# A change to a kernel

A Trainium2 kernel in raw Bass. Each change is traced through the code before it is run; then its result is given, and at the end why.

## The inputs

From the reference program:

~~~python
D_MODEL = 1024
BATCH = 1
SEQ = 128
DEPTH = 2
DEC_BATCH = 1
DEC_SEQ = 512
PAST_LEN = 128
GRID_W = 64
Q_BLOCK = 128
ROPE_THETA = 10000.0
DIFF_HEADS = 4
DIFF_HEAD_DIM = 64
DIFF_V_DIM = 2 * DIFF_HEAD_DIM
DIFF_QK_WIDTH = DIFF_HEADS * 2 * DIFF_HEAD_DIM
DIFF_WIDTH = DIFF_HEADS * DIFF_V_DIM
GQA_HEADS = 8
GQA_KV_HEADS = 2
GQA_HEAD_DIM = 64
GQA_GROUP = GQA_HEADS // GQA_KV_HEADS
GQA_WIDTH = GQA_HEADS * GQA_HEAD_DIM
GQA_KV_WIDTH = GQA_KV_HEADS * GQA_HEAD_DIM
FOURIER_GROUPS = 4
FOURIER_GROUP_DIM = 128
FOURIER_WIDTH = FOURIER_GROUPS * FOURIER_GROUP_DIM
N_BRANCH = 3
BRANCH_WIDTH = 512
IN_SIZES = (DIFF_QK_WIDTH, DIFF_QK_WIDTH, DIFF_WIDTH, GQA_WIDTH, GQA_KV_WIDTH, GQA_KV_WIDTH,
            FOURIER_WIDTH, N_BRANCH * D_MODEL)
IN_COLS = sum(IN_SIZES)
PEER_HEADS = 8
PEER_KEYS = 128
PEER_EXPERTS = PEER_KEYS * PEER_KEYS
PEER_QUERY_DIM = 128
PEER_HALF = PEER_QUERY_DIM // 2
PEER_TOPK = 16
PEER_CHUNK = 128
DEEPNORM_ALPHA = (2 * DEPTH) ** 0.25
def setup_inputs(seed: int = 0) -> dict:
    key = jax.random.key(seed)
    ks = jax.random.split(key, 24)
    def nrm(k, shape, scale):
        return jax.random.normal(k, shape, jnp.float32) * scale
    d = D_MODEL
    return {
        'x_prompt': nrm(ks[0], (BATCH, SEQ, d), 1.0),
        'x_sample': nrm(ks[1], (DEC_BATCH, DEC_SEQ, d), 1.0),
        'cache_diff_k': nrm(ks[2], (DEC_BATCH, DEPTH, PAST_LEN, DIFF_HEADS, 2 * DIFF_HEAD_DIM), 1.0),
        'cache_diff_v': nrm(ks[3], (DEC_BATCH, DEPTH, PAST_LEN, DIFF_HEADS, DIFF_V_DIM), 1.0),
        'cache_gqa_k': nrm(ks[4], (DEC_BATCH, DEPTH, PAST_LEN, GQA_KV_HEADS, GQA_HEAD_DIM), 1.0),
        'cache_gqa_v': nrm(ks[5], (DEC_BATCH, DEPTH, PAST_LEN, GQA_KV_HEADS, GQA_HEAD_DIM), 1.0),
        'c': nrm(ks[6], (DEC_BATCH, d), 1.0),
        'c_ctx': nrm(ks[7], (d,), 1.0),
        'w_mod': nrm(ks[8], (DEPTH, d, 6 * d), 0.5 * d ** -0.5),
        'b_mod': nrm(ks[9], (DEPTH, 6 * d), 0.01),
        'w_in': nrm(ks[10], (DEPTH, d, IN_COLS), d ** -0.5),
        'diff_lam': nrm(ks[11], (DEPTH, 4, DIFF_HEAD_DIM), 0.1),
        'diff_norm_g': 1.0 + nrm(ks[12], (DEPTH, DIFF_V_DIM), 0.01),
        'q_norm_g': 1.0 + nrm(ks[13], (DEPTH, GQA_HEAD_DIM), 0.01),
        'k_norm_g': 1.0 + nrm(ks[14], (DEPTH, GQA_HEAD_DIM), 0.01),
        'w_branch': nrm(ks[15], (DEPTH, N_BRANCH, BRANCH_WIDTH, d), DEEPNORM_BETA * BRANCH_WIDTH ** -0.5),
        'w_out': nrm(ks[16], (DEPTH, d, d), DEEPNORM_BETA * d ** -0.5),
        'ln_g': 1.0 + nrm(ks[17], (DEPTH, 2, d), 0.01),
        'ln_b': nrm(ks[18], (DEPTH, 2, d), 0.01),
        'peer_wq': nrm(ks[19], (DEPTH, d, PEER_HEADS * PEER_QUERY_DIM), d ** -0.5),
        'peer_subkeys': nrm(ks[20], (DEPTH, PEER_HEADS, 2, PEER_KEYS, PEER_HALF), PEER_HALF ** -0.5),
        'peer_u': nrm(ks[21], (DEPTH, PEER_EXPERTS, d), d ** -0.5),
        'peer_v': nrm(ks[22], (DEPTH, PEER_EXPERTS, d), DEEPNORM_BETA),
    }
def setup_inputs(seed=0):
    import zlib
    import numpy as np
    out = dict(_drawn_inputs(seed))
    spreads = {}
    factors = {'cache_diff_k': 7.599,
     'cache_diff_v': 7.265,
     'cache_gqa_k': 8.0,
     'cache_gqa_v': 8.0,
     'b_mod': 3.993,
     'diff_lam': 8.0,
     'diff_norm_g': 8.0,
     'q_norm_g': 8.0,
     'k_norm_g': 5.68}
    for name, (base, spread) in spreads.items():
        noise = np.random.default_rng([zlib.crc32(name.encode()), seed]).standard_normal(out[name].shape)
        drawn = base * np.exp(spread * noise) if base else spread * noise
        out[name] = __import__('jax').numpy.asarray(drawn.astype(out[name].dtype))
    for name, factor in factors.items():
        out[name] = (out[name] * factor).astype(out[name].dtype)
    return out
~~~

## The kernel

This version passes the check below. Parts that the changes do not touch are left out, as marked.

~~~python
from contextlib import ExitStack
from dataclasses import dataclass
import concourse.bass as bass
from concourse import mybir
from concourse.alu_op_type import AluOpType as ALU
F32 = mybir.dt.float32
F32R = mybir.dt.float32r
U32 = mybir.dt.uint32
BF16 = mybir.dt.bfloat16
ACT = mybir.ActivationFunctionType
AX = mybir.AxisListType
P = 128
D = 1024
KC = D // P
LAYERS = 2
NT = 5
T = NT * P
TILES = ((0, 1, 2), (3, 4))
FIRST = (0, 3)
COLS = (3 * P, 2 * P)
# ... lines 21 to 27 left out
RING = 4
SLOT = 2048
# ... lines 30 to 36 left out
MERGE_A, OUT_A = 37, 55
MERGE_B, WQA, MERGE_B2, OUT_B, SUB, WQB, PEER = 59, 62, 66, 81, 85, 86, 90
NB = KEYS // 2
PER_LAYER = PEER + 2 * NB
def merge_slot(group, n):
    if group == 0:
        return MERGE_A + n
    return MERGE_B + n if n < HALF else MERGE_B2 + n - HALF
def out_slot(group, k):
    return (OUT_A, OUT_B)[group] + k
POSITION = [n % RING for n in range(MERGE_A)] \
# ... lines 48 to 50 left out
FILLS = [POSITION.count(p) for p in range(RING + 1)]
# ... lines 52 to 64 left out
PAIR_STEPS = N_UNIT // 2
TILE_PAIRS = UNITS // 2
N_T = 3 * TILE_PAIRS + 6 * (PAIR_STEPS - TILE_PAIRS)
# ... lines 68 to 75 stand in the diff
NS = 2
ND = NT - NS
TD = ND * P
D0 = NS * P
# ... lines 80 to 89 left out
PHASES = 2 * NS
GB = 8
PER_TURN = 16
TURNS = P // PER_TURN
# ... lines 94 to 115 left out
def out_step(group, k):
    return (0, 4 * len(TILES[0]))[group] + len(TILES[group]) * k
# ... lines 118 to 124 stand in the diff
            return ctx.enter_context(nc.semaphore(name))
        slab_floats = 53200
# ... lines 127 to 139 left out
        sidx, _ = at("sidx", [NS, P], row_at, U32)
        sgate, _ = at("sgate", [NS, P], row_at + NS * P)
# ... lines 142 to 159 left out
        ring, o = at("ring", [RING, SLOT], o)
        ht_at = o
        hT, o = at("hT", [KC, T], o)
# ... lines 163 to 166 left out
        ring_lo, _ = at("ring_lo", [RING, SLOT], ring_at, F32R)
        hT_lo, _ = at("hT_lo", [KC, T], ht_at, F32R)
# ... lines 169 to 193 left out
        ring_4, _ = at("ring_4", [SLOT], ck_at + SLOT)
        ring_4_lo, _ = at("ring_4_lo", [SLOT], ck_at + SLOT, F32R)
        rot, _ = at("rot", [4, 1024], tmp_at)
        in_hi = [at("in_hi0", [SLOT], f_at, F32R)[0],
                 at("in_hi1", [SLOT], tmp_at + 4224, F32R)[0]]
# ... lines 199 to 203 left out
        mhi = [at("mhi0", [SLOT], z_at + 3 * D, F32R)[0], at("mhi1", [SLOT], ck_at, F32R)[0]]
        sg, t = at("sg", [2, T], tmp_at + 3840 + 2 * D)
        mtmp, t = at("mtmp", [T], t)
# ... lines 207 to 252 left out
        qT2_a, _ = at("qT2_a", [8, COLS[0]], k_at)
# ... lines 254 to 274 left out
        set_a = Picked(work_a, pairs_a, whole_a, cand16_a, sif16_a, sv_a, si_a, sif_a, idx_a, pv_a, pi_a, pif_a, pw_a, pm_a)
        set_c = Picked(work_a, pairs_a, whole_a, cand16_a, sif16_a, sv_a, si_a, sif_a, idx, pv_a, pi_a, pif_a, pw_a, pm_a)
        set_b = Picked(work, pairs, whole, cand16, sif16, sv, si, sif, idx, pv, pi, pif, pw, pm)
# ... lines 278 to 291 left out
        hT_hi, o = at("hT_hi", [KC, TD], q2_at, F32R)
# ... lines 293 to 298 left out
        ring_hi[1], o = at("ring_hi1", [SLOT], score_at, F32R)
# ... lines 300 to 324 left out
        slot_full = [sem(f"slot_full{i}") for i in range(RING + 1)]
# ... lines 326 to 374 left out
        h_hi_ready = sem("h_hi_ready")
        h_lo_ready = sem("h_lo_ready")
# ... lines 377 to 382 stand in the diff
        mT_hi_ready = sem("mT_hi_ready")
        mT_lo_ready = sem("mT_lo_ready")
        mg_full = sem("mg_full")
        sg_ready = sem("sg_ready")
        mg_done = sem("mg_done")
        out_full = sem("out_full")
# ... lines 389 to 408 left out
        hhi_ready = sem("hhi_ready")
# ... lines 410 to 430 left out
        def wait_slot(eng, l, n, extra=0):
            p = POSITION[n]
            eng.wait_ge(slot_full[p], 16 * (l * FILLS[p] + POSITION[:n].count(p) + 1 + extra))
# ... lines 434 to 438 left out
        for g in range(2):
            merges = []
            for n in range(6):
                done = 24 * g + 4 * n
                merges += [(mg_full, N_MG, done + 2), (mg_full, N_MG, done + 4), (mg_full, N_MG, done + 4)]
            outs = [(out_full, N_OUT, out_step(g, k + 1)) for k in range(4)]
            if g == 0:
                last_use += merges + outs
            else:
                last_use += merges[:HALF] + [(q_full, N_Q, 4 + k + 1) for k in range(4)] + merges[HALF:] + outs
# ... lines 449 to 461 left out
        def split_slot(group, g):
            return out_slot(group, g - 12) if g >= 12 else merge_slot(group, 3 * (g // 2) + 2 * (g % 2))
        def slot_at(n):
            return ring_4[:, :] if POSITION[n] == RING else ring[:, POSITION[n], :]
        def slot_lo_at(n):
            return ring_4_lo[:, :] if POSITION[n] == RING else ring_lo[:, POSITION[n], :]
        @block.sync
        def _(sp):
            def load(l, n):
# ... lines 471 to 478 stand in the diff
                    elif RING not in POSITION[:n] and POSITION[n] == RING:
                        sp.wait_ge(o_full, layer_at(l, N_UNIT, N_UNIT))
                    else:
# ... lines 482 to 493 stand in the diff
                                 ).then_inc(g_loaded[u], 16)
                sp.wait_ge(g_stored[0], layer_at(l, 16 * ND, 16 * ND))
                sp.wait_ge(g_early, 16 * (l + 1))
                load_g(0, 0)
                load_g(1, 1)
                sp.wait_ge(h_full, layer_at(l, 2 * NB, 2))
                sp.wait_ge(g_stored[1], layer_at(l, 16 * ND, 16 * ND))
                load(l, PEER + RING)
                with sp.Fori(0, NB // 2 - 2) as i:
                    for u in range(4):
                        b2 = u // 2
                        if u % 2 == 0:
                            sp.wait_ge(h_full, l * (2 * NB) + i * 4 + 2 * (b2 + 2))
                        else:
                            sp.wait_ge(v_full, l * NB + i * 2 + (b2 + 1))
                        sp.dma_start(ring[:, (RING + 1 + u) % RING, :],
                                     weights[bass.ds(l * PER_LAYER + i * 4 + (PEER + RING + 1 + u), 1)]
                                     .rearrange("o p f -> (o p) f")
                                     ).then_inc(slot_full[(RING + 1 + u) % RING], 16)
                        if u % 2 == 0:
                            sp.wait_ge(weighed, l * NB + i * 2 + (b2 + 1))
                            load_g(i * 2 + (2 + b2), b2)
                for s in range(2 * NB - 3, 2 * NB):
                    old = s - RING
                    if old % 2:
                        sp.wait_ge(h_full, layer_at(l, 2 * NB, 2 * ((old + 1) // 2 + 1)))
                    else:
                        sp.wait_ge(v_full, layer_at(l, NB, old // 2))
                    load(l, PEER + s)
                    if s < 2 * NB - 1:
                        b = s - (2 * NB - 3) + NB - 2
                        sp.wait_ge(weighed, layer_at(l, NB, b - 1))
                        load_g(b, b % 2)
            sp.wait_ge(layer_done, LAYERS)
            sp.dma_start(y.rearrange("t p d -> p t d"), x[:, :, :]).then_inc(y_stored, 16)
            sp.wait_ge(y_stored, 16)
        @block.gpsimd
        def _(pool):
# ... lines 532 to 534 left out
            for l in range(LAYERS):
# ... lines 536 to 542 left out
                pool.dma_start(one(x_wait).rearrange("o t p d -> p (o t) d"), x[:, :, :]).then_inc(x_away, 16)
                for k in range(N_IN):
                    p = POSITION[IN_SLOT[k]]
# ... lines 546 to 548 left out
                pool.wait_ge(blk_ready, layer_at(l, N_BLK, 2))
                pool.dma_start(one(new_gk).rearrange("o p n -> (o p) n"), zk[:, 0, :]).then_inc(kv_stored, 16)
                pool.wait_ge(z_ready, layer_at(l, N_Z, 5 * 9))
# ... lines 552 to 571 stand in the diff
                    if n == GB // 2:
                        pool.wait_ge(g_stored[1], layer_at(l, 16 * ND, 16 * ND))
                    if n >= GB:
# ... lines 575 to 580 left out
                for phase in range(PHASES):
                    if phase % 2 == 0:
                        pool.wait_ge(sidx_ready, layer_at(l, NS, phase // 2 + 1))
# ... lines 584 to 591 left out
        def _(pe):
# ... lines 593 to 599 left out
            with pe.Fori(0, LAYERS) as l:
                def three(out, a_hi, a_lo, b_hi, b_lo, first, final):
                    mm(out, a_hi, b_hi, start=first, stop=False)
                    mm(out, a_hi, b_lo, start=False, stop=False)
                    return mm(out, a_lo, b_hi, start=False, stop=final)
# ... lines 605 to 623 left out
                def ln_turn(part, src, tiles, first=0):
                    for t in tiles:
                        pe.wait_ge(xn_ready, layer_at(l, 10, 5 * part + t + 1))
                        for h in range(2):
# ... lines 628 to 633 left out
                            for c in range(4):
                                last = turn(bank(ln_bank(part, t, h), c * P, c * P + P),
                                            src[:, t - first, (4 * h + c) * P:(4 * h + c + 1) * P])
# ... lines 637 to 646 left out
                def project(k):
                    pe.wait_ge(in_lo_ready, layer_at(l, N_IN, k + 1))
                    w_hi = in_hi[k % 2][:, :].rearrange("p (k n) -> p k n", k=KC)
                    w_lo = ring_lo[:, POSITION[IN_SLOT[k]], :].rearrange("p (k n) -> p k n", k=KC)
# ... lines 651 to 816 left out
                def merge(group, j):
                    pos, half, dc = j // 8, j % 8 // 4, j % 4
                    n = BRANCHES[pos]
                    slot = merge_slot(group, 6 * pos + 3 * half + 1)
                    wb = slot_at(slot).rearrange("p (c n) -> p c n", c=4)
# ... lines 822 to 829 stand in the diff
                        pe.wait_ge(out_done, layer_at(l, N_OUT, out_step(0, 4) - 3 + j))
                    elif group and j < 6:
                        pe.wait_ge(mg_done, layer_at(l, N_MG, 24 + j - 3))
                    elif j >= 2:
                        pe.wait_ge(mg_done, layer_at(l, N_MG, 24 * group + j - 1))
# ... lines 835 to 842 left out
                    group_sum(y_part, wb[:, :, dc * P:dc * P + P], src).then_inc(mg_full, 1)
                def group_sum(out, a, b):
                    return group(out, [(a[:, c, :], b[:, c, :]) for c in range(4)])
                def project_out(grp):
                    pe.wait_ge(mg_done, layer_at(l, N_MG, 24 * grp + 23))
                    tiles = TILES[grp]
                    for k in range(4):
                        pe.wait_ge(olo_ready, layer_at(l, N_OLO, 4 * grp + k + 1))
                        w_hi = mhi[k % 2][:, :].rearrange("p (c n) -> p c n", c=KC)
                        w_lo = slot_lo_at(out_slot(grp, k)).rearrange("p (c n) -> p c n", c=KC)
                        for t in tiles:
                            i = t - tiles[0]
                            j = len(tiles) * k + i
                            if j >= 4:
                                pe.wait_ge(out_done, layer_at(l, N_OUT, out_step(grp, 0) + j - 3))
# ... lines 858 to 863 left out
                            last.then_inc(out_full, 1)
                def score_tile(t):
                    pe.wait_ge(qcur2_ready, l * len(TILES[1]) + t - TILES[1][0] + 1)
                    pe.wait_ge(score_ready, l * NT + t)
                    keys = ring[:, POSITION[SUB], 0:1024].rearrange("p (h n) -> p h n", h=HEADS)
# ... lines 869 to 874 left out
                def score_early(t):
                    if t:
                        pe.wait_ge(score_ready, layer_at(l, NT, t))
                    for h in range(HEADS):
                        for p in range(2):
                            r = slice(64 * p, 64 * p + 64)
                            last = mm(PS[:, 2048 + 1024 * p + h * P:2048 + 1024 * p + h * P + P],
                                      qT2_a[r, h, t * P:t * P + P], keys_a[r, h, :], start=True, stop=True)
                    last.then_inc(sc_full, 1)
                def queries(slot, j0, toks):
                    size = toks.stop - toks.start
                    for k in range(4):
# ... lines 887 to 891 left out
                        for n in range(2):
                            last = group(bank(b, c0 + n * size, c0 + n * size + size),
                                         [(w[:, c, n * P:n * P + P], hT[:, c, toks]) for c in range(KC)])
                        last.then_inc(q_full, 1)
                def tokens_first(t):
                    if t:
                        pe.wait_ge(htok_ready, layer_at(l, 2 * NS, 2 * t))
                    for h in range(2):
                        for c in range(4):
                            last = turn(bank(2 + h, c * P, c * P + P), hT[:, 4 * h + c, t * P:t * P + P])
# ... lines 902 to 912 left out
                for j in range(24):
                    merge(1, j)
                    if j == 3:
# ... lines 916 to 919 left out
                        pe.wait_ge(mg_done, layer_at(l, N_MG, 24 + 4))
# ... lines 921 to 1011 left out
        def _(act):
# ... lines 1013 to 1018 left out
            with act.Fori(0, LAYERS) as l:
# ... lines 1020 to 1042 left out
                def in_slot_hi(k):
                    if k < N_IN:
                        wait_slot(act, l, IN_SLOT[k])
                        nc.scalar.copy(in_hi[k % 2][:, :], ring[:, POSITION[IN_SLOT[k]], :]).then_inc(in_hi_ready, 1)
# ... lines 1047 to 1051 left out
                for t in range(NT):
# ... lines 1053 to 1058 left out
                    nc.scalar.copy(of_tile(h_hi, t), hT[:, :, t * P:t * P + P]).then_inc(h_hi_ready, 1)
                    if t == 2:
                        in_slot_hi(1)
                def project(k):
                    for t in range(NT):
# ... lines 1064 to 1069 left out
                        elif k == 2:
# ... lines 1071 to 1126 left out
                dft_out1(0)
                for k in range(1, 5):
                    dft_out1(k)
# ... lines 1130 to 1138 stand in the diff
                    act.wait_ge(mx_ready, layer_at(l, N_UNIT, g + 1))
                    s0 = 1536 * (g % 2)
                    for m in range(2):
# ... lines 1142 to 1144 left out
                def probs_out(g, m):
# ... lines 1146 to 1149 left out
                    for part in range(1 if t == 0 else 2):
# ... lines 1151 to 1153 left out
                        elif (part == 0) == fifth_first:
# ... lines 1155 to 1161 left out
                for d in range(0, N_UNIT, 2):
# ... lines 1163 to 1165 left out
                    if d == 8:
                        slot_hi(0, 0)
# ... lines 1168 to 1172 left out
                def merged_hi(group, c):
                    act.wait_ge(mg_done, layer_at(l, N_MG, 24 * group + 16 + c + 1))
# ... lines 1175 to 1179 left out
                def sigmoids(group, j):
                    act.wait_ge(mg_full, layer_at(l, N_MG, 24 * group + j + 1))
# ... lines 1182 to 1188 stand in the diff
                def restore(group):
                    for t in TILES[group]:
                        act.dma_start(x_mix[:, t, :], x_wait[bass.ds(l, 1), t].rearrange("o p d -> p (o d)")).then_inc(x_back[t], 16)
                    merged_hi(group, 7)
                    for g in (14, 15):
                        act.wait_ge(out_full, layer_at(l, N_OUT, out_step(group, g - 13)))
                        slot_hi(group, g)
                def queries_out(dst, j):
                    act.wait_ge(q_full, layer_at(l, N_Q, (j | 1 if j < 4 else j) + 1))
                    k = 2 * (j % 4)
                    size = dst.shape[2]
                    b, c0 = query_at(j, size)
                    nc.scalar.copy(dst[:, k:k + 2, :], bank(b, c0, c0 + 2 * size).rearrange("p (h n) -> p h n", h=2)
                                   ).then_inc(q_ready, 1)
                def expand_indices(t, b):
                    act.wait_ge(sif_ready, l * NT + t + 1)
                    nc.scalar.copy(b.sif16[:, :, :, :], b.sif[:, :, :].unsqueeze(3).broadcast_to([P, 16, TOPK, TOPK])
                                   ).then_inc(sif16_ready, 1)
                def exp_best(t, b):
                    act.wait_ge(best_ready, l * NT + t + 1)
                    A(b.pw[:, :, :], b.pv[:, :, :], ACT.Exp).then_inc(exp_ready, 1)
                slot_hi(0, 1)
                for j in range(24):
# ... lines 1212 to 1222 left out
                        rows_out(1)
                    sigmoids(0, j)
# ... lines 1225 to 1236 stand in the diff
                for j in range(24):
                    sigmoids(1, j)
                    if j == 1:
                        modulate(1, (0, 1))
                    if j == 3:
# ... lines 1242 to 1252 stand in the diff
                    if j in (8, 12):
                        t = (j - 8) // 4
                        for h in range(2):
                            act.wait_ge(htok_full, layer_at(l, 2 * NS, 2 * t + h + 1))
                            nc.scalar.copy(hT[:, 4 * h:4 * h + 4, t * P:t * P + P],
                                           bank(2 + h).rearrange("p (c n) -> p c n", c=4)).then_inc(htok_ready, 1)
                    if j == 13:
                        expand_indices(1, set_a)
                    if j == 16:
                        exp_best(1, set_a)
                restore(1)
                root(9, 4, 3)
# ... lines 1265 to 1270 stand in the diff
                def query_tile(t):
                    act.wait_ge(sc_full, l * NT + t)
# ... lines 1273 to 1275 left out
                def split_hi(s, n):
                    act.wait_ge(slot_full[s], 16 * (l * FILLS[s] + n + (POSITION[:PEER].count(s) + 1)))
                    nc.scalar.copy(ring_hi[s][:, :], ring[:, s, :]).then_inc(hi_ready, 1)
# ... lines 1279 to 1293 stand in the diff
                        def gate_quad(i, q):
                            act.wait_ge(oh_ready, l * N_QUAD + t * QUADS + i * 4 + (q + 1))
# ... lines 1296 to 1300 left out
                        def quad_out(i, u):
                            act.wait_ge(quad_full, l * N_QUAD + t * QUADS + i * 4 + (16 * half + u + 1))
                            nc.scalar.copy(st[:, :, bass.ds(i * 16 + 4 * u, 4)],
                                           bank(4 + u).rearrange("p (t j) -> p j t", t=4)).then_inc(quad_ready, 1)
                        if half == 0:
                            gate_quad(0, 0)
                            gate_quad(0, 1)
                        with act.Fori(0, 4 - half) as i:
                            for u in range(4):
                                gate_quad(i, 16 * half + u + 2)
                                quad_out(i, u)
                        if half:
# ... lines 1313 to 1316 left out
                        act.wait_ge(quad_ready, l * N_QUAD + t * QUADS + 16 * (half + 1))
                        parts = ((0, EARLY), (EARLY, NB)) if final and half == 1 else ((0, NB),)
                        for b0, b1 in parts:
                            act.dma_start(
                                gate_matrix.rearrange("b p (g n) -> p b g n", g=2 * ND)[:, b0:b1, bass.ds(t * 2 + half, 1), :]
                                .rearrange("p b g n -> p b (g n)"),
# ... lines 1323 to 1328 stand in the diff
                    expand_tile(t)
                expand_tile(ND - 1, final=True)
# ... lines 1331 to 1342 left out
                def picked_gelu(s):
                    act.wait_ge(picked_ready, layer_at(l, NS, s + 1))
                    A(weight[:, :], picked[:, :], ACT.Gelu).then_inc(picked_act, 1)
                def block_of(i, u):
                    b = i * 2 + u
                    gelu(b)
                    split_hi((3 + 2 * u) % RING, i + (3 + 2 * u) // RING)
                    weight_hi(b, u)
                    split_hi((4 + 2 * u) % RING, i + (4 + 2 * u) // RING)
                act.wait_ge(g_stored[0], layer_at(l, 16 * ND, 16 * ND))
                split_hi(2, 0)
                gelu(0, False)
                split_hi(3, 0)
                weight_hi(0, 0)
                split_hi(0, 1)
                block_of(0, 1)
                for phase in range(PHASES):
                    first, final = phase * TURNS, phase * TURNS + TURNS
                    with act.Fori(max(first, 1), min(final, NB // 2 - 1)) as i:
# ... lines 1362 to 1366 left out
                split_hi(3, NB // 2 - 1)
# ... lines 1368 to 1372 left out
        def _(dve):
# ... lines 1374 to 1385 left out
            with dve.Fori(0, LAYERS) as l:
# ... lines 1387 to 1405 left out
                def h_low(t):
                    ts = slice(t * P, t * P + P)
                    dve.wait_ge(h_hi_ready, layer_at(l, NT, t + 1))
                    tt(hT_lo[:, :, ts], hT[:, :, ts], of_tile(h_hi, t).bitcast(F32), ALU.subtract).then_inc(h_lo_ready, 1)
# ... lines 1410 to 1440 left out
                for t in range(NT):
                    dve.wait_ge(xT_full, layer_at(l, N_XT, 2 * t + 2))
                    for c in range(4):
                        k = 4 + c
                        s = 0 if t == 0 else 1
                        last = ts_(hT[:, k, t * P:t * P + P], bank(4 + (2 * t + 1) % 4, c * P, c * P + P),
# ... lines 1447 to 1498 left out
                mod_add(5)
                dve.wait_ge(kv_stored, 64 * (l + 1))
# ... lines 1501 to 1507 stand in the diff
                    dve.wait_ge(s_full, layer_at(l, N_UNIT, g + 1))
                    s0 = 1536 * (g % 2)
# ... lines 1510 to 1564 left out
                def gated(group, j):
                    size = COLS[group]
                    dve.wait_ge(sg_ready, layer_at(l, N_MG, 24 * group + j + 1))
# ... lines 1568 to 1581 left out
                def mixed_in(group, j):
# ... lines 1583 to 1588 left out
                    dve.wait_ge(out_full, layer_at(l, N_OUT, out_step(group, 0) + j + 1))
# ... lines 1590 to 1600 left out
                def renormed(t, k):
                    inverse_root(k, [t])
                    post_norm(x_mix, lnr, [t])
                    dve.drain()
                    for h in range(2):
                        nc.vector.bn_stats(stats[:, t, h, :], x[:, t, 512 * h:512 * h + 512])
# ... lines 1607 to 1744 left out
                def listed(t):
                    chosen(t, set_a, sgate[:, t, :])
# ... lines 1747 to 1750 left out
                def pick(t, gates, expanded):
                    best_eight(t, set_b, late)
                    dve.wait_ge(tile_expanded, expanded)
                    found_eight(set_b, late, 0)
                    found_eight(set_b, late, 1)
                    next_eight(set_b)
                    found_next(set_b)
                    pair_sums(set_b)
                    pairs_found(set_b)
                    pairs_next(set_b)
                    places(set_b)
                    looked_up(t, set_b)
                    return chosen(t, set_b, gates)
                def hidden(n):
                    t, b = n // 11, set_a
                    step = n % 11
                    if step == 0:
                        best_eight(t, b, early)
                    if step in (1, 2):
                        found_eight(b, early, step - 1)
                    if step == 3:
                        next_eight(b)
                    if step == 4:
                        found_next(b)
                    if step == 5:
                        pair_sums(b)
                    if step == 6:
                        pairs_found(b)
                    if step == 7:
                        pairs_next(b)
                    if step == 8:
                        places(b)
                    if step == 9:
                        looked_up(t, b)
                    if step == 10:
                        listed(t)
# ... lines 1787 to 1797 stand in the diff
                        hidden(16)
                    if j == 14:
                        hidden(17)
                        hidden(18)
                    if 15 <= j < 21:
                        hidden(j + 4)
                merged_lo(1, 6)
# ... lines 1805 to 1811 stand in the diff
                for t in TILES[1]:
                    normalise(t, xn2[:, t - FIRST[1], :]).then_inc(xn_ready, 1)
                for n in range(25, 32):
                    hidden(n)
                chosen(2, set_c, idx[:, 2, :]).then_inc(idx_ready, 1)
# ... lines 1817 to 1833 left out
                with dve.Fori(1, ND) as t:
                    pick(t + NS, idx[:, 2, :], l * ND + t + 1).then_inc(idx_ready, 1)
                    expand(t)
                dve.wait_ge(hhi_ready, l + 1)
                tt(hT_lo[:, :, D0:T], hT[:, :, D0:T], hT_hi[:, :, :].bitcast(F32), ALU.subtract).then_inc(hlo_ready, 1)
# ... lines 1839 to 1841 left out
                sums = [acc[:, 0, :].rearrange("p (c n) -> p c n", c=KC), acc[:, 1, :].rearrange("p (c n) -> p c n", c=KC),
                        spare[:, :].rearrange("p (c n) -> p c n", c=KC), hT[:, :, 0:P]]
# ... lines 1844 to 1853 left out
                def rows_of(phase, turn, c):
# ... lines 1855 to 1859 left out
                    if phase % 2 == 0:
                        hs = hT[:, :, s * P:s * P + P]
# ... lines 1862 to 1865 left out
                def two_blocks(phase, i, final=False):
                    if phase % 2:
                        copy(weight16[:, :], weight[:, bass.ds((i - phase * TURNS) * PER_TURN, PER_TURN)])
                    for u in range(2):
# ... lines 1870 to 1876 left out
                        if not (final and u == 1):
# ... lines 1878 to 1881 left out
                        if not (final and u == 1):
# ... lines 1883 to 1903 left out
                for phase in range(PHASES):
                    first, final = phase * TURNS, phase * TURNS + TURNS
# ... lines 1906 to 1909 left out
                    if phase % 2 == 0:
                        copy(pick16[:, :], pick16[:, :]).then_inc(picked_ready, 1)
                        dve.wait_ge(picked_act, layer_at(l, NS, phase // 2 + 1))
# ... lines 1913 to 1927 left out
                for t in range(ND):
                    stt(x[:, NS + t, :], x[:, NS + t, :], ALPHA, mixed[:, t, :], ALU.mult, ALU.add)
                dve.drain()
                for t in range(NS, NT):
# ... lines 1932 to 1939 left out
def constants(np):
# ... lines 1941 to 1961 left out
    dft = [(g(ang) / np.sqrt(f(4 * P))).astype(np.float32).reshape(4, P, 4 * P).transpose(1, 0, 2).reshape(P, SLOT)
           for g in (np.cos, np.sin)]
    return table, dft
def weight_stream(np, w_mod, w_in, w_branch, w_out, peer_wq, peer_subkeys, peer_u, peer_v, dft):
    out = np.zeros((LAYERS, PER_LAYER, P, SLOT), np.float32)
    def columns(w, c0, width=256):
        return w[:, c0:c0 + width].reshape(-1, P, width).transpose(1, 0, 2).reshape(P, -1)
    for l in range(LAYERS):
# ... lines 1970 to 1976 left out
        for group in range(2):
            for pos, n in enumerate((2, 0, 1)):
                for half in range(2):
                    m = 6 * pos + 3 * half
# ... lines 1981 to 1983 left out
                    s[merge_slot(group, m + 1)] = columns(branch, 512 * half, 512)
                    for g in range(2):
                        s[merge_slot(group, m + 2 * g)] = columns(w_in[l], 2816 + n * D + 512 * half + 256 * g)
            for k in range(4):
                s[out_slot(group, k)] = columns(w_out[l], 256 * k)
        for k in range(4):
            s[WQA + k] = s[WQB + k] = columns(peer_wq[l], 256 * k)
        s[SUB, :, 0:1024] = peer_subkeys[l].transpose(1, 3, 0, 2).reshape(P, 1024)
        u = peer_u[l].reshape(P, NB, 2, KC, P).transpose(1, 4, 3, 2, 0).reshape(NB, P, SLOT)
        v = peer_v[l].reshape(P, NB, 2, D).transpose(1, 0, 2, 3).reshape(NB, P, SLOT)
# ... lines 1994 to 1997 left out
    return out.reshape(LAYERS * PER_LAYER, P, SLOT)
def build(nc):
    def dram(name, shape, kind):
        return nc.dram_tensor(name, shape, F32, kind=kind).ap()
    ins = {n: dram(n, s, "ExternalInput") for n, s in (
        ("weights", (LAYERS * PER_LAYER, P, SLOT)), ("u_rows", (LAYERS * EXPERTS, D)),
# ... lines 2004 to 2006 left out
    outs = {n: dram(n, s, "ExternalOutput") for n, s in (
        ("y", (NT, P, D)), ("new_dk", (LAYERS, P, 512)), ("new_dv", (LAYERS, P, 512)),
# ... lines 2009 to 2015 stand in the diff
    rows = np.concatenate([i["diff_lam"].reshape(LAYERS, 256), i["q_norm_g"], i["k_norm_g"], i["diff_norm_g"]], 1)
    b = i["b_mod"]
# ... lines 2018 to 2033 left out
def kernel(**inputs):
# ... lines 2035 to 2042 left out
    return (y[0:1], y[1:].reshape(1, 512, D),
            r["new_dk"].reshape(1, LAYERS, P, 4, P), r["new_dv"].reshape(1, LAYERS, P, 4, P),
            r["new_gk"].reshape(1, LAYERS, P, 2, 64), r["new_gv"].reshape(1, LAYERS, P, 2, 64))
~~~

## The check

Each version is built for the chip and then run in the instruction-level simulator with its race detector on. The run must end, and the outputs must be finite and agree with the reference within bounds. A version can fail by a data race, a semaphore race, a deadlock, NaN or inf, wrong values, a read of memory that it has not written, or a refusal by the build. The simulator fills memory that was never written with NaN and refuses most reads of bytes that still belong to an earlier tile.

## Change 1, to the kernel above

~~~diff
--- before.py
+++ after.py
@@ -68,8 +68,8 @@
 N_BR = NT
 N_MG = 48
 N_OUT = 20
-N_MHI = 32
-N_MLO = 24
+N_SPLITS = 12
+N_MHI = 20
 N_OLO = 8
 N_MT = 2 * KC
 N_Q = 12
@@ -118,7 +118,7 @@
 def layer_at(l, per_layer, n):
     return l * per_layer + n
 def trunk(nc, weights, u_rows, v_rows, consts, x_in, cond, bcol, rows, lnrows, cache_k, cache_v, x_wait,
-          y, new_dk, new_dv, new_gk, new_gv, gate_matrix):
+          y, new_dk, new_dv, new_gk, new_gv, gate_matrix, gate_splits):
     ctx = ExitStack()
     with ctx:
         def sem(name):
@@ -377,6 +377,9 @@
         in_hi_ready = sem("in_hi_ready")
         in_lo_ready = sem("in_lo_ready")
         mhi_ready = sem("mhi_ready")
+        mhi_full = [sem(f"mhi_full{i}") for i in range(2)]
+        hi_stored = [sem(f"hi_stored{i}") for i in range(2)]
+        lo_stored = [sem(f"lo_stored{i}") for i in range(2)]
         mlo_ready = sem("mlo_ready")
         olo_ready = sem("olo_ready")
         keys_full = sem("keys_full")
@@ -471,8 +474,25 @@
                 sp.dma_start(slot_at(n),
                              weights[bass.ds(l * PER_LAYER + n, 1)].rearrange("o p f -> (o p) f")
                              ).then_inc(slot_full[POSITION[n]], 16)
+            def store_lo(l, g):
+                sp.wait_ge(mlo_ready, layer_at(l, N_SPLITS, g + 1))
+                sp.dma_start(gate_splits[2 * g + 1], slot_lo_at(split_slot(0, g)).bitcast(F32)).then_inc(lo_stored[g % 2], 16)
+            def load_hi(l, g):
+                if g < 2:
+                    sp.wait_ge(out_full, layer_at(l, N_OUT, out_step(0, g + 3)))
+                else:
+                    sp.wait_ge(mg_full, layer_at(l, N_MG, 24 + 2 * (g - 1)))
+                sp.wait_ge(hi_stored[g % 2], layer_at(l, 8 * N_SPLITS, 16 * (g // 2 + 1)))
+                sp.dma_start(mhi[g % 2][:, :].bitcast(F32), gate_splits[2 * g]).then_inc(mhi_full[g % 2], 16)
+            def load_lo(l, g):
+                n = split_slot(1, g)
+                sp.wait_ge(lo_stored[g % 2], layer_at(l, 8 * N_SPLITS, 16 * (g // 2 + 1)))
+                sp.dma_start(slot_lo_at(n).bitcast(F32), gate_splits[2 * g + 1]).then_inc(slot_full[POSITION[n]], 16)
+            split_of = [{split_slot(group, g): g for g in range(N_SPLITS)} for group in range(2)]
             with sp.Fori(0, LAYERS) as l:
                 for n in range(PEER + RING):
+                    if n - 4 in split_of[0]:
+                        store_lo(l, split_of[0][n - 4])
                     if n < RING:
                         if n in (0, RING - 1):
                             sp.wait_ge(ring_free, l * 2 + (1 if n == 0 else 2))
@@ -482,12 +502,29 @@
                         before = max(k for k in range(n) if POSITION[k] == POSITION[n])
                         s, per, value = last_use[before]
                         sp.wait_ge(s, layer_at(l, per, value))
+                        if before in split_of[0]:
+                            g = split_of[0][before]
+                            sp.wait_ge(lo_stored[g % 2], layer_at(l, 8 * N_SPLITS, 16 * (g // 2 + 1)))
                     if n == WQA:
                         sp.wait_ge(out_full, layer_at(l, N_OUT, out_step(0, 4)))
                         sp.dma_start(keys_a[:, :, :].rearrange("p h n -> p (h n)"),
                                      weights[bass.ds(l * PER_LAYER + SUB, 1), :, 0:HEADS * P].rearrange("o p f -> (o p) f")
                                      ).then_inc(keys_full, 16)
-                    load(l, n)
+                    for half in range(6):
+                        if n == merge_slot(1, 3 * half + 1):
+                            if half:
+                                load_hi(l, 2 * half)
+                        if n == merge_slot(1, 3 * half + 2):
+                            if half == 0:
+                                load_hi(l, 0)
+                            else:
+                                load_hi(l, 2 * half + 1)
+                    if n == WQA:
+                        load_hi(l, 1)
+                    if n in split_of[1]:
+                        load_lo(l, split_of[1][n])
+                    else:
+                        load(l, n)
                 def load_g(b, u):
                     sp.dma_start(G[:, u, :, :, :].rearrange("p g j t -> p (g j t)"),
                                  gate_matrix[bass.ds(b, 1)].rearrange("o p n -> (o p) n")
@@ -552,20 +589,18 @@
                 pool.dma_start(one(new_dk).rearrange("o p n -> (o p) n"), z[:, 0, 0, :]).then_inc(kv_stored, 16)
                 pool.dma_start(one(new_dv).rearrange("o p n -> (o p) n"), V[:, 0, 0:512]).then_inc(kv_stored, 16)
                 pool.dma_start(one(new_gv).rearrange("o p n -> (o p) n"), V[:, 0, 512:640]).then_inc(kv_stored, 16)
-                def slot_lo(group, g):
-                    n = split_slot(group, g)
-                    pool.wait_ge(mhi_ready, layer_at(l, N_MHI, 16 * group + g + 1))
+                def slot_lo(g):
+                    n = split_slot(0, g)
+                    pool.wait_ge(mhi_ready, layer_at(l, N_MHI, g + 1))
                     nc.gpsimd.tensor_tensor(slot_lo_at(n), slot_at(n), mhi[g % 2][:, :].bitcast(F32),
                                             ALU.subtract).then_inc(mlo_ready, 1)
                 for g in range(10):
-                    slot_lo(0, g)
+                    slot_lo(g)
                 pool.wait_ge(row_full, layer_at(l, 2, 2))
                 pool.dma_start(lnr[:, :, :], lnrows[l * 2:l * 2 + 1].rearrange("o a n -> (o a n)")
                                .partition_broadcast(P)).then_inc(ln1_rows, 16)
                 for g in range(10, 12):
-                    slot_lo(0, g)
-                for g in range(12):
-                    slot_lo(1, g)
+                    slot_lo(g)
                 pool.wait_ge(g_stored[0], layer_at(l, 16 * ND, 16 * ND))
                 def gather(phase, k):
                     n = phase * P + k
@@ -822,8 +857,11 @@
                     g = j // 2
                     size = COLS[group]
                     ts = slice(FIRST[group] * P, FIRST[group] * P + size)
-                    if j % 2 == 0:
-                        pe.wait_ge(mlo_ready, layer_at(l, N_MLO, 12 * group + g + 1))
+                    if j % 2 == 0 and group == 0:
+                        pe.wait_ge(mlo_ready, layer_at(l, N_SPLITS, g + 1))
+                    elif j % 2 == 0:
+                        wait_slot(pe, l, split_slot(1, g))
+                        pe.wait_ge(mhi_full[g % 2], layer_at(l, 8 * N_SPLITS, 16 * (g // 2 + 1)))
                     wg_hi = mhi[g % 2][:, :].rearrange("p (c n) -> p c n", c=KC)
                     wg_lo = slot_lo_at(split_slot(group, g)).rearrange("p (c n) -> p c n", c=KC)
                     if group and j < 4:
@@ -1130,9 +1168,14 @@
                     dft_out2(k - 1)
                 dft_out2(4)
                 def slot_hi(group, g):
-                    n = split_slot(group, g)
+                    n = out_slot(group, g - 12) if g >= 12 else split_slot(group, g)
                     wait_slot(act, l, n)
+                    if group == 0 and 2 <= g < 14:
+                        act.wait_ge(hi_stored[g % 2], layer_at(l, 8 * N_SPLITS, 16 * (g // 2)))
                     nc.scalar.copy(mhi[g % 2][:, :], slot_at(n)).then_inc(mhi_ready, 1)
+                    if g < 12:
+                        act.wait_ge(mhi_ready, layer_at(l, N_MHI, g + 1))
+                        act.dma_start(gate_splits[2 * g], mhi[g % 2][:, :].bitcast(F32)).then_inc(hi_stored[g % 2], 16)
                 def exps(g):
                     t, u = unit(g)
                     w = P if t == 0 else 640
@@ -1182,7 +1225,7 @@
                     if j >= 2:
                         act.wait_ge(mg_done, layer_at(l, N_MG, 24 * group + j - 1))
                     A(sg[:, j % 2, 0:COLS[group]], merge_banks(group, j)[1], ACT.Sigmoid).then_inc(sg_ready, 1)
-                    if j % 2 and (group == 0 or j >= 4):
+                    if j % 2 and (group == 0 or j >= 21):
                         slot_hi(group, j // 2 + 2)
                     if j >= 17:
                         merged_hi(group, j - 17)
@@ -1225,12 +1268,8 @@
                     if j == 1:
                         root(2, 20)
                 restore(0)
-                act.wait_ge(out_full, layer_at(l, N_OUT, out_step(0, 3)))
-                slot_hi(1, 0)
                 for t in TILES[0]:
                     root(3 + t, t + 1, t)
-                act.wait_ge(out_full, layer_at(l, N_OUT, out_step(0, 4)))
-                slot_hi(1, 1)
                 for t in TILES[0]:
                     root(6 + t, t + 1, t)
                 act.wait_ge(mod_ready, layer_at(l, 2, 2))
@@ -1242,11 +1281,8 @@
                         for q in range(4):
                             queries_out(qT2_a[:, :, 0:P], q)
                         modulate(1, [2])
-                        for q in range(4, 7):
+                        for q in range(4, 8):
                             queries_out(qT2_a[:, :, P:3 * P], q)
-                        slot_hi(1, 2)
-                        queries_out(qT2_a[:, :, P:3 * P], 7)
-                        slot_hi(1, 3)
                         expand_indices(0, set_a)
                     if j == 5:
                         exp_best(0, set_a)
@@ -1265,6 +1301,7 @@
                 root(10, 5, 4)
                 root(11, NT, 3)
                 modulate(1, TILES[1])
+                expand_indices(2, set_a)
                 for q in range(8, 12):
                     queries_out(qT2, q)
                 act.drain()
@@ -1279,15 +1316,17 @@
                 def expand_tile(t, first=False, final=False):
                     if not final:
                         query_tile(t + (NS + 1))
-                    expand_indices(t + NS, set_c if first else set_b)
-                    exp_best(t + NS, set_c if first else set_b)
+                    else:
+                        nc.scalar.copy(hT_hi[:, :, :], hT[:, :, D0:T]).then_inc(hhi_ready, 1)
+                        split_hi(0, 0)
+                    if first:
+                        exp_best(NS, set_c)
+                    else:
+                        expand_indices(t + NS, set_b)
+                        exp_best(t + NS, set_b)
                     act.wait_ge(idxT_full, l * ND + t + 1)
                     nc.scalar.copy(idxT[:, :, :].rearrange("p a n -> p (a n)"), bank(4, 0, 3 * P)).then_inc(idxT_ready, 1)
                     for half in range(2):
-                        if final and half == 1:
-                            nc.scalar.copy(hT_hi[:, :, :], hT[:, :, D0:T]).then_inc(hhi_ready, 1)
-                            split_hi(0, 0)
-                            split_hi(1, 0)
                         if not first:
                             act.wait_ge(g_stored[half], 16 * (l * ND + t))
                         st = stg[:, half, :, :, :].rearrange("p b j t -> p (b j) t")
@@ -1323,6 +1362,8 @@
                                 stg[:, half, b0:b1, :, :].rearrange("p b j t -> p b (j t)")
                                 ).then_inc(g_early if b1 == EARLY else g_stored[half], 16)
                     nc.scalar.copy(used, const[:, 0:1]).then_inc(tile_expanded, 1)
+                    if final:
+                        split_hi(1, 0)
                 wait_slot(act, l, SUB)
                 expand_tile(0, first=True)
                 with act.Fori(1, ND - 1) as t:
@@ -1501,7 +1542,7 @@
                 dve.wait_ge(f2_full, layer_at(l, N_F, N_F))
                 def out_lo(group, k):
                     n = out_slot(group, k)
-                    dve.wait_ge(mhi_ready, layer_at(l, N_MHI, 16 * group + 12 + k + 1))
+                    dve.wait_ge(mhi_ready, layer_at(l, N_MHI, (12, 16)[group] + k + 1))
                     tt(slot_lo_at(n), slot_at(n), mhi[k % 2][:, :].bitcast(F32), ALU.subtract).then_inc(olo_ready, 1)
                 def maxima(g):
                     w = P if unit(g)[0] == 0 else 640
@@ -1787,11 +1828,10 @@
                 for j in range(24):
                     gated(1, j)
                     if j == 3:
-                        for n in range(6):
+                        for half in lo_stored:
+                            dve.wait_ge(half, layer_at(l, 8 * N_SPLITS, 8 * N_SPLITS))
+                        for n in range(8):
                             hidden(n)
-                    if j == 4:
-                        hidden(6)
-                        hidden(7)
                     if 5 <= j < 13:
                         hidden(j + 3)
                     if j == 13:
@@ -1805,7 +1845,8 @@
                 merged_lo(1, 7)
                 for j in range(8):
                     mixed_in(1, j)
-                renormed(3, 9)
+                    if j == 6:
+                        renormed(3, 9)
                 renormed(4, 10)
                 aggregate(TILES[1])
                 inverse_root(11, TILES[1])
@@ -2009,7 +2050,8 @@
         ("new_gk", (LAYERS, P, P)), ("new_gv", (LAYERS, P, P)))}
     gate_matrix = dram("gate_matrix", (NB, P, 2 * TD), "Internal")
     x_wait = dram("x_wait", (LAYERS, NT, P, D), "Internal")
-    trunk(nc, **ins, **outs, gate_matrix=gate_matrix, x_wait=x_wait)
+    gate_splits = dram("gate_splits", (2 * N_SPLITS, P, SLOT), "Internal")
+    trunk(nc, **ins, **outs, gate_matrix=gate_matrix, x_wait=x_wait, gate_splits=gate_splits)
 def layouts(np, i):
     c = np.ascontiguousarray
     table, dft = constants(np)
~~~

### Trace

1. Hunks in order.
- Constants: `N_MHI` goes 32→20, `N_MLO` goes, and `N_SPLITS` = 12 comes.
- `trunk` takes a DRAM buffer `gate_splits`, [24, 128, 2048].
- Six semaphores are new: `mhi_full[2]`, `hi_stored[2]`, `lo_stored[2]`.
- SP stores the group 0 low halves (`store_lo`), and for group 1 reloads `mhi` (`load_hi`) and the low slots (`load_lo`).
- Pool drops group 1's `slot_lo`.
- PE's group 1 merges wait on `slot_full` and `mhi_full`.
- ACT's `slot_hi` stores high halves for g < 12. Its group 1 calls shrink to g = 12..15.
- ACT moves `expand_indices(2, ...)` earlier, and `hT_hi`, `split_hi(0,0)` and `split_hi(1,0)` within the final `expand_tile`.
- DVE has new `out_lo` counts, `hidden(6)` and `hidden(7)` at j = 3 behind `lo_stored` waits, and `renormed(3, 9)` after `mixed_in(1, 6)`.
- `build` declares the buffer.

2. Slot numbers. `split_slot(0,g)` gives 37, 39, 40, 42, ..., 52, 54. `split_slot(1,g)` gives 59, 61, 66, 68, 69, 71, ..., 78, 80, from MERGE_B = 59, HALF = 3 (59 to 61 precede WQA = 62) and MERGE_B2 = 66. Branch slots are 60, 67, 70, ..., 79.

3. `mhi_ready` counts. Group 0 increments for g = 0..15 and group 1 for 12..15, so 20 = `N_MHI`. Group 1's j = 21 gives `slot_hi(1, 12)` and j = 23 gives 13; `restore` gives 14 and 15. DVE waits for `(12, 16)[group] + k + 1`: 13..16 and 17..20. Pool waits for g+1 in 1..12. The counts agree.

4. High stores. Could ACT's DMA read `mhi` before the copy lands? `act.wait_ge(mhi_ready, ... g + 1)` stands between them. Could the next copy overwrite a buffer being stored? g = 2 waits `hi_stored[0]` ≥ 16, g = 12 waits 96, g = 13 waits 96 on the other parity. Each parity gets six stores, 96 = 8·12 per layer. At most one store per semaphore is in flight, so partial increments cannot mix.

5. Low stores. `store_lo(g)` runs at n = slot+4 after `mlo_ready` ≥ g+1. First trip: n = 41, g = 0. Last: n = 58, g = 11. The bytes are overwritten by the next load of that position, which waits `lo_stored` through `if before in split_of[0]`. Can two stores of one parity overlap? g = 0 stores at 41, g = 2 at 44. With five positions in rotation slot 37 is reused at 42, where SP waits for 16 first. The POSITION tail is left out, but five rotating positions fit `RING + 1`. Middle: g = 6 (46) stores at 50 and is awaited at 51; g = 8 stores at 53.

6. g = 11 at n = 58 needs `slot_hi(0, 11)`, issued in `sigmoids(0, 19)`, which needs merges through j = 19 and slots through 52, plus slot 54. All were issued earlier by SP. g = 0 needs slot 37 and ACT at d = 8; SP reached 40 already. No cycle in printed lines.

7. `load_hi` placement: g = 0 at n = 61, 1 at 62, 2 at 67, 3 at 68, 4 at 70, 5 at 71, ..., 10 at 79, 11 at 80. g = 0 waits `out_full` ≥ out_step(0,3) = 9, which ends out k = 2, last user of `mhi[0]`. g = 1 waits 12, ending k = 3 on `mhi[1]`. g = 2 waits `mg_full` ≥ 26, ending j = 0, 1. g = 11 waits 44, ending j = 18, 19, the users of g = 9. DVE's read in `out_lo` precedes PE through `olo_ready`.

8. n = 64 reuses 60 and needs `mg_full` 28, j = 0..3: slots 59, 60, 61 and `load_hi(0)`, `load_hi(1)`, all issued by 62. `load_hi(4)` at 70 needs 30, j = 4, 5: low slot 66, `load_hi(2)` and branch 67, issued. `load_hi(5)` at 71 needs 32: g = 3, issued at 68. The queries at j = 3 use 62..65, also issued. The order holds.

9. PE side. Group 1 even j waits `wait_slot(pe, l, split_slot(1, g))` and `mhi_full[g % 2]` ≥ 16(g//2+1). Loads of one parity are separated by `mg_full`. ACT's `slot_hi(1, 12)` at j = 21 overwrites g = 10's buffer after `mg_full` ≥ 24+22; j = 23 likewise for g = 11. The DRAM reads of layer 0 are thereby finished before layer 1's stores.

10. Bits and legality. Both DMAs use `bitcast(F32)` on a 4-byte type, so there is no cast; the Trainium skill allows no cast on SP or ACT queues. Values come from rounded F32R writes and return unchanged. Completion is taken from full counts of 16, as the Trainium skill's DMA page demands.

11. `expand_indices(2, set_a)`: set_c shares `sif_a` and `sif16_a` with set_a, so the bytes and signal are the same. It waits `sif_ready` ≥ 5l+3, signalled by `hidden(26)` or near, after DVE's `normalise` calls. `modulate` needs only those, so ACT and DVE do not block each other. Overlap with `qT2` is excluded because the earlier order wrote `sif16_a` while `qT2` was live.

12. DVE. At j = 3 all low stores ended before n = 59 or soon after, so the `lo_stored` wait of 96 is met. Steps 6 and 7 precede `places`, so the ACT expansion is not needed by them. `mixed_in(1, 6)` is tile 3, k = 3 (j = 2k+i), its last. `renormed(3, 9)` needs `root(9, 4, 3)`, after `restore(1)`, which needs `out_full` 12+4; `mixed_in(1, 6)` already took 12+7. `root(9, 4, 3)` counts tile by tile; the signal's line is left out.

13. Final `expand_tile`. `hT_hi` begins at `q2_at`, which may cover `qT2` and perhaps `qcur2`. Is `score_tile(4)` done? ACT issued `query_tile(4)` in expand_tile(1), then took PE signals `idxT_full` and `quad_full`. If PE scores tile 4 before those, as the pairing suggests, matmuls finish in order and the read is closed. PE's loop is left out, as is `ring_hi[0]`'s place. `ring_hi[1]` lies at `score_at`; its copy now comes later, after all quads. `hi_ready` order stays 0, 1, 2, 3.

14. Weighing. No printed count or wait fails. The riskiest new access is the DMA write of `mhi` in `load_hi`, closed by the `out_full` and `mg_full` waits; the earlier `hT_hi` copy rests on unseen layout and PE order. The forecast is that the version passes, with a data race at the final tile the main alternative.

Verdict before the run: it passes the check (chance of passing: 75 in 100).

### Result

The version passed the check.

## Why change 1 passed

A near version failed with a semaphore race:

~~~text
SemaphoreRace: Activation (I-13700) waits for semaphore $165 hi_stored >= 16, which can be met by Activation (I-13093) (incremented it to 16) and also by Activation (I-13677) (incremented it to 32): on hardware the wait may pass after either.
~~~

From that version to this one (the hunks that bear on the fault; 4 others are left out):

~~~diff
--- before.py
+++ after.py
@@ -379,6 +379,6 @@
         mhi_ready = sem("mhi_ready")
         mhi_full = [sem(f"mhi_full{i}") for i in range(2)]
-        hi_stored = sem("hi_stored")
-        lo_stored = sem("lo_stored")
+        hi_stored = [sem(f"hi_stored{i}") for i in range(2)]
+        lo_stored = [sem(f"lo_stored{i}") for i in range(2)]
         mlo_ready = sem("mlo_ready")
         olo_ready = sem("olo_ready")
@@ -1171,9 +1172,9 @@
                     wait_slot(act, l, n)
                     if group == 0 and 2 <= g < 14:
-                        act.wait_ge(hi_stored, layer_at(l, 16 * N_SPLITS, 16 * (g - 1)))
+                        act.wait_ge(hi_stored[g % 2], layer_at(l, 8 * N_SPLITS, 16 * (g // 2)))
                     nc.scalar.copy(mhi[g % 2][:, :], slot_at(n)).then_inc(mhi_ready, 1)
                     if g < 12:
                         act.wait_ge(mhi_ready, layer_at(l, N_MHI, g + 1))
-                        act.dma_start(gate_splits[2 * g], mhi[g % 2][:, :].bitcast(F32)).then_inc(hi_stored, 16)
+                        act.dma_start(gate_splits[2 * g], mhi[g % 2][:, :].bitcast(F32)).then_inc(hi_stored[g % 2], 16)
                 def exps(g):
                     t, u = unit(g)
~~~

The version passes. The place most likely to break was reuse of `mhi[g % 2]`: ACT stores it to `gate_splits[2 * g]` and later copies slot g + 2 over it.

In the near version both parities raised one `hi_stored`. For g = 2 the wait was `16 * (g - 1)` = 16, with the stores of g = 0 and g = 1 both issued and no wait on `hi_stored` between them. The message fits: the wait for 16 (I-13700) can be met by I-13093, which incremented to 16, or by I-13677, which incremented to 32. These are stores 0 and 1, since only the store in `slot_hi` raises `hi_stored`, and only g = 2 makes ACT wait for 16. The Trainium skill's DMA page gives the rule. A DMA's 16 is made of separate engine completions, so increments of two DMAs in flight can together reach 16 before the first has finished. The copy could then overwrite bytes that store 0 is still reading.

Here `.then_inc(hi_stored[g % 2], 16)` gives each buffer its own semaphore. `act.wait_ge(hi_stored[g % 2], layer_at(l, 8 * N_SPLITS, 16 * (g // 2)))` stands before the next copy and store of that parity. Each semaphore thus has at most one store in flight: 16 for g = 2 and 3, 96 for g = 12 and 13, 96 per layer.

The trace in hindsight. The forecast was right. Step 4 decided it, with "At most one store per semaphore is in flight", which is exactly what the near version lacked.

Step 5 assumes five rotating positions, since the tail of `POSITION` is left out. Step 11 infers the layout of `sif16_a` against `qT2` from the earlier order, and guesses the signal at "`hidden(26)` or near". Step 12 does not see the line signalling `root(9, 4, 3)`, and does not say why DVE awaits the low stores. Step 13 rests on PE's unseen loop and on the place of `hT_hi`. The pass settles these doubts for the simulator only; nothing was run on a chip.

To carry over. When a change adds DMA stores from alternating buffers, count the DMAs that can be in flight on each semaphore at every partial wait. An increment that such a wait does not count must be ordered after the wait or after the increments that it counts; a semaphore for each buffer, with a full-count wait before that semaphore's next DMA, is one way to ensure this.
